# A change to a kernel

A Trainium2 kernel in raw Bass. Each change is traced through the code before it is run; then its result is given, and at the end why.

## The inputs

From the reference program:

~~~python
D_MODEL = 1024
BATCH = 1
SEQ = 256
DEPTH = 2
GRID_W = 64
CTX_LEN = 256
HEADS_A = 4
HD_A = 64
VD_A = 2 * HD_A
WIDTH_A = HEADS_A * VD_A
HEADS_B = 4
KV_HEADS_B = 2
REP_B = HEADS_B // KV_HEADS_B
HD_B = 64
WIDTH_B = HEADS_B * HD_B
WINDOW = 128
BLOCK = 128
CONV_CH = 256
CONV_K = 31
MIX_WIDTH = WIDTH_A + WIDTH_B + CONV_CH
SEG_QA = HEADS_A * 2 * HD_A
SEG_KA = HEADS_A * 2 * HD_A
SEG_VA = HEADS_A * VD_A
SEG_QB = HEADS_B * HD_B
SEG_KB = KV_HEADS_B * HD_B
SEG_VB = KV_HEADS_B * HD_B
SEG_UC = 2 * CONV_CH
IN_WIDTH = SEG_QA + SEG_KA + SEG_VA + SEG_QB + SEG_KB + SEG_VB + SEG_UC
SPLIT_POINTS = (SEG_QA,
                SEG_QA + SEG_KA,
                SEG_QA + SEG_KA + SEG_VA,
                SEG_QA + SEG_KA + SEG_VA + SEG_QB,
                SEG_QA + SEG_KA + SEG_VA + SEG_QB + SEG_KB,
                SEG_QA + SEG_KA + SEG_VA + SEG_QB + SEG_KB + SEG_VB)
N_EXPERTS = 16
N_GROUPS = 4
EXPERTS_PER_GROUP = N_EXPERTS // N_GROUPS
TOP_K = 2
def setup_inputs(seed: int = 0) -> dict:
    key = jax.random.key(seed)
    ks = jax.random.split(key, 24)
    D = D_MODEL
    def nrm(k, shape, s):
        return jax.random.normal(k, shape, jnp.float32) * s
    return {
        'x': nrm(ks[0], (BATCH, SEQ, D), 1.0),
        'c': nrm(ks[1], (BATCH, D), 1.0),
        'ctx': nrm(ks[2], (BATCH, CTX_LEN, D), 1.0),
        'c_ctx': nrm(ks[3], (D,), 1.0),
        'w_ada': nrm(ks[4], (DEPTH, D, 6 * D), 0.5 * D ** -0.5),
        'b_ada': nrm(ks[5], (DEPTH, 6 * D), 0.02),
        'g_mix': 1.0 + nrm(ks[6], (DEPTH, D), 0.05),
        'w_in': nrm(ks[7], (DEPTH, D, IN_WIDTH), D ** -0.5),
        'diff_lambda': nrm(ks[8], (DEPTH, 4, HD_A), 0.1),
        'diff_norm_g': 1.0 + nrm(ks[9], (DEPTH, VD_A), 0.05),
        'attn_sink': nrm(ks[10], (DEPTH, HEADS_B), 0.5),
        'conv_w': nrm(ks[11], (DEPTH, CONV_K, CONV_CH), CONV_K ** -0.5),
        'conv_b': nrm(ks[12], (DEPTH, CONV_CH), 0.02),
        'conv_ln_g': 1.0 + nrm(ks[13], (DEPTH, CONV_CH), 0.05),
        'conv_ln_b': nrm(ks[14], (DEPTH, CONV_CH), 0.02),
        'w_out': nrm(ks[15], (DEPTH, MIX_WIDTH, D), MIX_WIDTH ** -0.5),
        'g_ffn': 1.0 + nrm(ks[16], (DEPTH, D), 0.05),
        'router_w': nrm(ks[17], (D, N_EXPERTS), D ** -0.5),
        'router_bias': nrm(ks[18], (N_EXPERTS,), 0.01),
        'w1': nrm(ks[19], (DEPTH, N_EXPERTS, D, EXPERT_FF), D ** -0.5),
        'w3': nrm(ks[20], (DEPTH, N_EXPERTS, D, EXPERT_FF), D ** -0.5),
        'w2': nrm(ks[21], (DEPTH, N_EXPERTS, EXPERT_FF, D), EXPERT_FF ** -0.5),
        'g_final': 1.0 + nrm(ks[22], (D,), 0.05),
    }
def setup_inputs(seed=0):
    import zlib
    import numpy as np
    out = dict(_drawn_inputs(seed))
    spreads = {}
    factors = {'diff_lambda': 2.881,
     'attn_sink': 25.563,
     'conv_b': 6.345,
     'conv_ln_g': 3.389,
     'conv_ln_b': 8.0,
     'diff_norm_g': 3.422}
    for name, (base, spread) in spreads.items():
        noise = np.random.default_rng([zlib.crc32(name.encode()), seed]).standard_normal(out[name].shape)
        drawn = base * np.exp(spread * noise) if base else spread * noise
        out[name] = jnp.asarray(drawn.astype(out[name].dtype))
    for name, factor in factors.items():
        out[name] = (out[name] * factor).astype(out[name].dtype)
    return out
~~~

## The kernel

This version passes the check below. Parts that the changes do not touch are left out, as marked.

~~~python
import itertools
import math
from contextlib import ExitStack
import concourse.bass as bass
import numpy as np
from concourse import mybir
P = 128
D = 1024
KD = D // P
S_LAT = 256
S_CTX = 256
TOK = S_LAT + S_CTX
TILES = TOK // P
DEPTH = 2
# ... lines 15 to 23 left out
SLOT = 32
SLOT_BITS = SLOT.bit_length() - 1
NG = P // SLOT
NW = D // NG
NCF = E_F // P
BMAX = 2 * TOK // SLOT + E_N
CB = BMAX + 4
PEEL = 4
# ... lines 32 to 36 left out
CHUNK = 512
QUADS = 6 * D // CHUNK // 4
OUT_N = D // CHUNK
RING = 6
HT_HOME, AREA_HOME, SPLIT_HOME, SPARE_HOME, LATE_HOME = range(RING, RING + 5)
HOMES = RING + 5
# ... lines 43 to 51 left out
C_SLOT = C_TOK + TILES
C_COL = C_SLOT + P
# ... lines 54 to 112 left out
def bank_plan():
    uses, plan, turn = [0] * 8, {}, {}
    def put(key, banks=range(8), bank=None):
        if bank is None:
            name = tuple(banks)
            bank = name[turn.get(name, 0) % len(name)]
            turn[name] = turn.get(name, 0) + 1
        plan[key] = (bank, uses[bank])
        uses[bank] += 1
    put(("c",), bank=0)
    for l in range(DEPTH):
        nq = TILES if l == 0 else 2
# ... lines 125 to 167 left out
        for step in attention_steps(l):
# ... lines 169 to 183 left out
            elif step[0] == "F":
                put(("modf", 1, 2), (4, 5))
            elif step[0] == "B":
                put(("lb", 1), (4, 5))
            else:
                put(("MA", l, step[1]), (4, 5))
        for step in route_steps(l):
            if step[0] == "W":
                put(("wo", l) + step[1:])
            elif step[0] == "T":
                for h in range(2):
                    put(("h2T", l, step[1], h))
            else:
# ... lines 197 to 202 stand in the diff
def ring_plan():
    uses, order, front, experts = [0] * HOMES, list(range(RING)), [], []
    for l in range(DEPTH):
        row, names = {}, front_units(l)
        for n, name in enumerate(names):
            x = order[n % RING]
            row[name] = (x, uses[x])
            uses[x] += 1
        front.append(row)
        turn = [order[(len(names) + n) % RING] for n in range(RING)]
        if l == 0:
            turn += [HT_HOME, LATE_HOME, AREA_HOME, SPLIT_HOME, SPARE_HOME]
        else:
            turn += [HT_HOME, AREA_HOME, SPARE_HOME, LATE_HOME, SPLIT_HOME]
        row, last = [], {}
# ... lines 218 to 235 left out
    last = {j[0]: j for j in in_jobs(l)}
# ... lines 237 to 262 left out
    nq = units[-1][0] + 1
# ... lines 264 to 300 left out
    nq = TILES if l == 0 else 2
# ... lines 302 to 305 left out
def hybrid_moe_kernel(nc, A):
# ... lines 307 to 310 left out
    with ctx:
        def sb(name, shape, dt=fp32):
# ... lines 313 to 315 left out
        def sems(name, n):
            return [sem(f"{name}_{k}") for k in range(n)]
# ... lines 318 to 338 left out
        late = sb("late", [P, 6, CHUNK])
# ... lines 340 to 352 left out
        area = sb("area", [P, AW])
        at = [0]
        def cut(width, start=None):
            if start is not None:
                at[0] = start
            piece = area[:, at[0]:at[0] + width]
            at[0] += width
            assert at[0] <= AW, at[0]
            return piece
# ... lines 362 to 364 left out
        G = cut(2 * TOK).rearrange("p (c t) -> p c t", c=2)
# ... lines 366 to 394 left out
        H2 = cut(TILES * D, 3 * D).rearrange("p (t d) -> p t d", t=TILES)
        at[0] += 2 * D
        HTR_AT = at[0]
# ... lines 398 to 414 left out
        rkf = cut(2 * TILES).rearrange("p (k t) -> p k t", k=2)
# ... lines 416 to 424 left out
        TG = cut(CB).bitcast(i32)
        TS = cut(CB).bitcast(i32)
        TW = cut(CB)
        TK = cut(CB)
        gidx = [cut(1).bitcast(i32) for _ in range(2)]
        sidx = [cut(1).bitcast(i32) for _ in range(2)]
        xg = cut(2 * NW)
        xs = cut(NW)
        YM_AT = at[0]
        xT = cut(NW, 0)
        sg = cut(P)
        gg = cut(P)
        gT = cut(P)
        ym = cut(2 * NW)
        oht = cut(S_LAT)
        G0 = [cut(NW) for _ in range(2)]
        ROWS0 = cut(S_LAT)
        ymx = cut(NW)
        gb = cut(NW)
        of_cond = [cut(CB) for _ in range(2)]
        EX_AT = max(at[0], 2816)
# ... lines 446 to 451 stand in the diff
        piece_step = HTR_AT - EX_AT
        assert EX_AT + UNIT // 2 <= U7_AT and HTR_AT + UNIT // 2 <= R_AT and EX_AT + 2 * piece_step <= AW
        assert EX_AT >= 2 * D and U7_AT >= 9 * D // 2
        YL = cut(TILES * D, U7_AT).rearrange("p (t d) -> p t d", t=TILES)
        YA = [YL[:, 0], YL[:, 1], gate[:, 0], gate[:, 1]]
        YB = [YL[:, 2], YL[:, 3], area[:, 7 * D // 2:9 * D // 2], area[:, HTR_AT + D:HTR_AT + 2 * D]]
        GFIN = area[:, AW - NW - D:AW - NW]
        G4 = area[:, AW - NW:AW]
        SQ = [area[:, c:c + D] for c in range(HTR_AT, HTR_AT + TILES * D, D)]
        SQ[1] = YA[1]
        ROWS1 = area[:, AW - UNIT // 2:AW - UNIT // 2 + S_LAT]
        assert YM_AT <= AW - UNIT // 2 and UNIT // 2 >= S_LAT + NW + D
        ps = ctx.enter_context(nc.psum_tensor("ps", [P, 8, CHUNK], fp32))
        modD = nc.dram_tensor("mod_rows", [DEPTH, 2, 6 * D], fp32).ap()
        h2D = [nc.dram_tensor(f"h2_rows_{l}", [routed(l), D], fp32).ap() for l in range(DEPTH)]
        yD = nc.dram_tensor("expert_rows", [2 * TOK, D], fp32).ap()
        full = sems("bank_full", 8)
        evict = sems("bank_evicted", 8)
        ring_full = sems("ring_full", HOMES)
        ring_free = sems("ring_free", HOMES)
# ... lines 472 to 480 left out
        phase = sem("phase")
        c_in = sem("c_in")
        bias_in = sems("bias_in", 3)
        mod_sb = sem("mod_rows_made")
        mod_out = {(l, q): sem(f"mod_rows_stored_{l}_{q}") for l in range(DEPTH) for q in (1, 2)}
        ss_done = sem("squares_summed")
        rs_done = sem("rstd_made")
        y_done = sem("normed")
# ... lines 489 to 491 left out
        u_done = sems("logits_scaled", DEPTH)
        sig_done = sems("logit_exps", DEPTH)
# ... lines 494 to 502 left out
        nm_done = sems("negmax", DEPTH)
        pr_done = sems("probs", DEPTH)
        o_ss = sems("head_squares", DEPTH)
        o_rs = sems("head_rstd", DEPTH)
        o_done = sems("heads_normed", DEPTH)
        gate_in = sems("gate_in", DEPTH)
        gate2_in = sem("ffn_gate_in")
        bc_in = sems("ffn_rows_in", DEPTH)
        bc_done = sems("ffn_scale_made", DEPTH)
        x_add = sems("residual_added", DEPTH)
        ss2 = sems("squares2", DEPTH)
        rs2 = sems("rstd2", DEPTH)
        h2_done = sems("h2_made", DEPTH)
        h2_out = sems("h2_stored", DEPTH)
        m_done = sem("choices_made")
# ... lines 518 to 523 stand in the diff
        xt_rdy = sems("xT_copied", DEPTH)
        gt_rdy = sems("gT_copied", DEPTH)
        w13_full = sems("w13_product", DEPTH)
        si_rdy = sems("silu_made", DEPTH)
        g_rdy = sems("hidden_made", DEPTH)
        w2_full = sems("w2_product", DEPTH)
        y_rdy = sems("y_copied", DEPTH)
        scat = sems("y_scattered", 2)
        dve_passed = sem("dve_waits_passed")
        y_zero = sem("latent_y_zeroed")
        y_in = sems("y_in", TILES)
        ya_in = sems("first_choice_y_in", TILES)
        act_passed = sem("act_waits_passed")
        comb = sems("y_added", DEPTH)
        pool_chain = sem("pool_chain")
        gidx_set = sems("gather_rows_set", DEPTH)
# ... lines 540 to 542 left out
        pool_passed = sem("pool_waits_passed")
# ... lines 544 to 546 left out
        def bank(key):
            return ps[:, PLAN[key][0], :]
        def claim(pe, key):
            b, u = PLAN[key]
            if u:
                pe.wait_ge(evict[b], u)
        def made(ins, key):
            ins.then_inc(full[PLAN[key][0]], 1)
        def wait_made(e, key):
            b, u = PLAN[key]
            e.wait_ge(full[b], u + 1)
        def taken(ins, key):
            ins.then_inc(evict[PLAN[key][0]], 1)
# ... lines 560 to 562 left out
        def barrier(e, n):
            e.drain().then_inc(phase, 1)
            e.wait_ge(phase, 4 * n)
        def hold(e, semaphore, value, passed):
            e.wait_ge(semaphore, value)
            e.sem_inc(passed, 1)
        def bar(l, k):
            return 2 * l + {2: 1, 5: 2, 6: 2}[k]
# ... lines 571 to 576 left out
        IN_COL = {"qa": 0, "ka": 1, "va": 2, "b": 3, "uc": 4}
        FRONT, EXPERTS = ring_plan()
        def pieces(l, x):
            def rows(piece):
                return piece.rearrange("p (r n) -> p r n", n=CHUNK)
            if x < RING:
                return [ring[:, x]]
            if x == HT_HOME:
                return [HT[:]]
            if x == AREA_HOME:
                return [rows(area[:, U7_AT:U7_AT + UNIT])]
            if x == SPLIT_HOME:
                return [rows(area[:, EX_AT + a * piece_step:EX_AT + a * piece_step + UNIT // 2]) for a in range(2)]
            if x == LATE_HOME:
                return [late[:], rows(cst[:, C_TRI:C_TRI + 2 * CHUNK])]
            if l == DEPTH - 1:
                return [rows(XG[:, 2:TILES + 2].rearrange("p t d -> p (t d)"))]
            return [rows(gate.rearrange("p c d -> p (c d)")), rows(area[:, AW - UNIT // 2:AW])]
# ... lines 595 to 599 left out
        def home(l, n):
            return EXPERTS[l][n][0]
        def landed(e, l, n):
            x, u = EXPERTS[l][n]
            before = sum(16 * len(pieces(m, x)) for m in range(l + 1) for y, _ in EXPERTS[m][:n + 1 if m == l else None] if y == x)
            e.wait_ge(ring_full[x], before + 16 * sum(y == x for m in range(l + 1) for y, _ in FRONT[m].values()))
# ... lines 606 to 611 left out
        def arrived(e, l, n):
            e.wait_ge(ring_full[slot(l, n)], 16 * (use(l, n) + 1))
# ... lines 614 to 624 left out
        w2_v = A["w2"].rearrange("l e (p k) n -> l e p k n", p=P)
        y_v = yD.rearrange("(k t p) d -> p t k d", k=2, p=P)
        block = ctx.enter_context(nc.Block())
        @block.sync
        def _(sp):
            def load(l, n, src):
                if use(l, n):
                    sp.wait_ge(ring_free[slot(l, n)], use(l, n))
                dst = unit_of_ada(slot(l, n)) if n[0] == "ada" else ring[:, slot(l, n)]
                sp.dma_start(dst, src).then_inc(ring_full[slot(l, n)], 16)
            sp.dma_start(X[:, 0:2], A["x"].rearrange("b (t p) d -> p (b t) d", p=P)).then_inc(x_in, 16)
            sp.dma_start(X[:, 2:4], A["ctx"].rearrange("b (t p) d -> p (b t) d", p=P)).then_inc(x_in, 16)
            for l in range(DEPTH):
                names = front_units(l)
                if l == 0:
# ... lines 640 to 646 stand in the diff
                    elif name[0] == "ada":
                        q, j = divmod(name[2], 4)
                        src = w_ada_v[name[1], :, 2 * j:2 * j + 2, q * 4 * CHUNK:(q + 1) * 4 * CHUNK]
                    elif name[0] == "out":
                        src = w_out_v[l, :, :, name[1] * CHUNK:(name[1] + 1) * CHUNK]
                    else:
                        src = w_in_v[l, :, :, IN_COL[name[0]] * CHUNK:(IN_COL[name[0]] + 1) * CHUNK]
                    load(l, name, src)
                    if l and name == names[0]:
                        x, u = max((y for y in EXPERTS[0] if y[0] == LATE_HOME), key=lambda y: y[1])
                        sp.wait_ge(ring_free[x], u + 1)
                        sp.dma_start(cst[:, C_TRI:C_TRI + 2 * CHUNK], A["cst"][:, C_TRI:C_TRI + 2 * CHUNK]).then_inc(cst2_in, 16)
                    if l and name == names[1]:
                        x, u = max((y for y in EXPERTS[0] if y[0] == AREA_HOME), key=lambda y: y[1])
                        sp.wait_ge(ring_free[x], u + 1)
                        sp.wait_ge(nb_ready, l)
                        even = sp.value_load(nb[0:1, E_N + 4:E_N + 5], min_val=16 * (E_N // 2 - 1), max_val=16 * BMAX)
                        odd = sp.value_load(nb[0:1, E_N + 5:E_N + 6], min_val=16 * (E_N // 2 - 1), max_val=16 * BMAX)
                        hold(sp, scat[0], even, sp_passed)
                        hold(sp, scat[1], odd, sp_passed)
                        for i in range(2):
                            sp.dma_start(YA[i], y_v[:, i, 0]).then_inc(ya_in[i], 16)
                            sp.dma_start(YB[i], y_v[:, i, 1]).then_inc(y_in[i], 16)
                    if l == 0 and name == ("half", 1, 1):
                        sp.dma_start(rows_in[:, late_rows], A["rows"][:, late_rows]).then_inc(par2_in, 16)
                        sp.dma_start(cst[:, late_cst], A["cst"][:, late_cst]).then_inc(cst2_in, 16)
                if l == 0:
                    zeros = A["cst"][:, C_ZERO:C_ZERO + P].unsqueeze(1).to_broadcast([P, D // P, P])
# ... lines 675 to 680 stand in the diff
                    if n >= RING:
                        landed(sp, l, n - 2)
                    if first and n == 3 and l == 0:
                        sp.wait_ge(h2_done[l], TILES)
                    if first and x == HT_HOME:
                        sp.wait_ge(x_add[l], routed(l) // P)
                        if l:
                            for j in range(NG):
                                c0 = 5 * D + j * NW
                                sp.dma_start(G4[SLOT * j:SLOT * (j + 1)], modD[l, 0:1, c0:c0 + NW].broadcast_to([SLOT, NW])).then_inc(gate2_in, 16)
                            sp.dma_start(GFIN, A["g_final"].rearrange("(a n) -> a n", a=1).broadcast_to([P, D])).then_inc(fin_g, 16)
                            sp.dma_start(ROWS1, A["cst"][:, C_W:C_ALL]).then_inc(gate2_in, 16)
                    if first and x == LATE_HOME:
                        sp.wait_ge(oh_done[l], 1)
# ... lines 695 to 709 stand in the diff
        @block.gpsimd
        def _(pool):
            g = nc.gpsimd
            chain = [0]
            def link(ins):
                chain[0] += 1
# ... lines 716 to 723 left out
            def pass_barrier(n):
                pool.sem_inc(phase, 1)
                pool.wait_ge(phase, 4 * n)
            def load_bias(n):
                l_, q = MODS[n]
                if n == 0:
                    for h in range(2):
                        for w in range(2):
                            for c in range(4):
                                col = w * D + h * CHUNK + c * P
                                pool.dma_start(bias0[32 * c:32 * c + 32, h * NW + w * P:h * NW + (w + 1) * P],
                                               A["b_ada"][0:1, col:col + P].broadcast_to([32, P])).then_inc(bias_in[0], 16)
                    return
                for j in range(4):
                    col = (4 * q + j) * CHUNK
                    pool.dma_start(bias_of(n)[32 * j:32 * j + 32, :],
                                   A["b_ada"][l_:l_ + 1, col:col + CHUNK].broadcast_to([32, CHUNK])).then_inc(bias_in[n % 3], 16)
            def store_mod(n):
                l_, q = MODS[n]
                for j in range(4):
                    col = (4 * q + j) * CHUNK
                    pool.dma_start(modD[l_, :, col:col + CHUNK], mst_of(MODS[n])[32 * j:32 * j + 2, :]).then_inc(mod_out[MODS[n]], 16)
            def load_ffn_rows(l):
                if l == 0:
                    x, u = EXPERTS[l][3]
                    pool.wait_ge(ring_free[x], u)
                for cnd in range(2 if l == 0 else 1):
                    for v in range(2):
                        pool.dma_start(ffn_rows(l, cnd)[:, v], modD[l, cnd:cnd + 1, (3 + v) * D:(4 + v) * D].broadcast_to([P, D])).then_inc(bc_in[l], 16)
                pool.dma_start(ffn_gain(l), A["g_ffn"][l:l + 1, :].broadcast_to([P, D])).then_inc(bc_in[l], 16)
            for l in range(DEPTH):
# ... lines 755 to 758 left out
                if l == 0:
                    for i in range(TILES):
                        pool.wait_ge(ss_done, i + 1)
                        rsqrt(rstd[:, i:i + 1], ss[:, i:i + 1], ms[:, i:i + 1], D).then_inc(rs_done, 1)
# ... lines 763 to 775 left out
                pass_barrier(bar(l, 2))
# ... lines 777 to 780 left out
                for cnd in range(conds):
                    pool.dma_start(gate[:, cnd], modD[l, cnd:cnd + 1, 2 * D:3 * D].broadcast_to([P, D])).then_inc(gate_in[l], 16)
# ... lines 783 to 794 left out
                for i in range(nq):
                    pool.wait_ge(ss2[l], i + 1)
                    rsqrt(rstd[:, i:i + 1], ss[:, i:i + 1], ms[:, i:i + 1], D).then_inc(rs2[l], 1)
                link(g.memset(xg[:], 0.0))
                pool.wait_ge(pl_done, l + 1)
                pool.wait_ge(h2_out[l], 16 * nq)
# ... lines 801 to 808 stand in the diff
                    else:
                        g.tensor_copy(at_, TG[:, bass.ds(n, 1)]).then_inc(gidx_set[l], 1)
                        hold(pool, gidx_set[l], made_ + 1, pool_passed)
                    pool.indirect_dma_start(xg[:, r * NW:(r + 1) * NW], None, h2_rows, bass.IndirectOffsetOnAxis(ap=at_, axis=0),
                                            bounds_check=routed(l) * NG - 1, oob_is_err=False).then_inc(gath[l][r], 16)
                def scatter(m, r):
                    if not isinstance(m, int):
                        hold(pool, scat[r], pool.snap(sent) * 8, pool_passed)
                    g.tensor_copy(sidx[r], TS[:, bass.ds(m, 1)]).then_inc(sidx_set, 1)
                    hold(pool, sidx_set, m + 1, pool_passed)
# ... lines 819 to 825 stand in the diff
                    for r in range(2):
                        gather(PEEL + r, r, r)
                    made = pool.alloc_register("pool_gathers")
                    pool.reg_mov(made, 2)
                    with pool.Fori(PEEL // 2 + 1, pairs) as i:
                        for r in range(2):
                            gather(2 * i + r, r, pool.snap(made) + r)
                        pool.reg_add(made, made, 2)
                    for i in range(nq):
                        pool.wait_ge(ss_done, TILES * (l + 1) + i + 1)
                        rsqrt(rstd[:, i:i + 1], ss[:, i:i + 1], ms[:, i:i + 1], D).then_inc(rs_done, 1)
                    barrier(pool, bar(l, 6))
# ... lines 838 to 840 left out
                for r in range(2):
                    gather(PEEL + r, r, r)
                    scatter(r, r)
                landed_odd = pool.value_load(nb[0:1, E_N + 2:E_N + 3], min_val=16 * (E_N // 2), max_val=16 * BMAX)
                sent = pool.alloc_register(f"pool_blocks_{l}")
                pool.reg_mov(sent, 2)
                with pool.Fori(PEEL // 2 + 1, pairs) as i:
                    for r in range(2):
                        gather(2 * i + r, r, pool.snap(sent) + r)
                        scatter(pool.snap(sent) + r, r)
                    pool.reg_add(sent, sent, 2)
                for r in range(2):
                    scatter(pool.snap(sent) + r, r)
# ... lines 854 to 865 stand in the diff
            s = nc.scalar
            act.dma_start(CR[0:8, :], A["c"].rearrange("b (r n) -> (b r) n", n=P)).then_inc(c_in, 16)
            act.dma_start(CR[8:16, :], A["c_ctx"].rearrange("(r n) -> r n", n=P)).then_inc(c_in, 16)
            act.dma_start(ident, A["cst"][:, C_ID:C_ID + P]).then_inc(cst_in, 16)
            act.dma_start(PR, A["rows"][:, 0:P]).then_inc(par_in, 16)
            act.wait_ge(c_in, 32)
            s.activation(CRS[0:16, :], CR[0:16, :], ACT.Silu).then_inc(c_silu, 1)
            def third(l, i):
                act.wait_ge(comb[l], i + 1)
                s.activation(SQ[i], X[:, i], ACT.Square, accum_out=ss[:, i:i + 1]).then_inc(ss_done, 1)
            for l in range(DEPTH):
# ... lines 877 to 911 left out
                def copy_T(job):
# ... lines 913 to 915 left out
                    src = bank(key).rearrange("p (b t) -> p b t", b=4)
# ... lines 917 to 968 left out
                barrier(act, bar(l, 2))
# ... lines 970 to 1005 left out
                def second(i):
                    act.wait_ge(x_add[l], i + 1)
                    s.activation(H2[:, i], X[:, i], ACT.Square, accum_out=ss[:, i:i + 1]).then_inc(ss2[l], 1)
# ... lines 1009 to 1018 left out
                def store_h2(i):
                    act.wait_ge(h2_done[l], i + 1)
                    act.dma_start(h2D[l].rearrange("(t p) d -> t p d", p=P)[i], H2[:, i]).then_inc(h2_out[l], 16)
# ... lines 1022 to 1041 left out
                if l == DEPTH - 1:
                    with act.Fori(0, blocks) as b:
                        act.wait_ge(w13_full[l], b + 1)
# ... lines 1045 to 1050 left out
                    act.dma_start(out_v[:, 1, D // 2:D], X[:, 1, D // 2:D]).then_inc(stored, 16)
                    act.wait_ge(stored, 48)
                    barrier(act, bar(l, 6))
                    return
                act.wait_ge(mod_out[0, 2], 64)
                for cnd in range(2):
                    for j in range(NG):
                        c0 = 5 * D + j * NW
                        act.dma_start(G0[cnd][SLOT * j:SLOT * (j + 1)], modD[l, cnd:cnd + 1, c0:c0 + NW].broadcast_to([SLOT, NW])).then_inc(gate2_in, 16)
                act.dma_start(ROWS0, A["cst"][:, C_W:C_ALL]).then_inc(gate2_in, 16)
# ... lines 1061 to 1072 stand in the diff
        def _(dve):
            v = nc.vector
            wait_made(dve, ("c",))
            dve.wait_ge(setup, 1)
            taken(v.tensor_copy(SC[:, :, 0:2], bank(("c",))[:, 0:16].rearrange("p (c k) -> p k c", c=2)), ("c",))
            def parameters():
                wait_made(dve, ("par",))
                taken(v.tensor_copy(PC[:].rearrange("p l a -> p (l a)"), bank(("par",))[:, 0:DEPTH * ROWS_N]), ("par",))
            def conv_weights():
                wait_made(dve, ("cw",))
                taken(v.tensor_copy(CW[:].rearrange("p c k -> p (c k)"), bank(("cw",))[:, 0:2 * DEPTH * KCONV]), ("cw",))
# ... lines 1084 to 1143 left out
            def add_first(l, i):
                dve.wait_ge(ya_in[i], 16 * (l + 1))
                v.tensor_tensor(X[:, i], X[:, i], YA[i], ALU.add)
                dve.drain()
            def add_second(l, i):
                dve.wait_ge(y_in[i], 16 * (l + 1))
                return v.tensor_tensor(X[:, i], X[:, i], YB[i], ALU.add)
            def add_sums(l, i):
                x_ = X[:, i].rearrange("p (a n) -> p a n", a=NG)
                v.tensor_tensor(x_, x_, ps[:, B_SUM:B_SUM + NG, i * NW:(i + 1) * NW], ALU.add).then_inc(comb[l], 1)
            def router_rows(l):
                for cnd in range(2):
                    v.tensor_tensor(RM[:, cnd], rw, FA[:, 1, cnd].unsqueeze(2).to_broadcast([P, KD, E_N]), ALU.mult)
                    v.tensor_tensor(WM[l][:, :, cnd], rw, FA[:, 0, cnd].unsqueeze(2).to_broadcast([P, KD, E_N]), ALU.mult)
                dve.drain().then_inc(rm_done, 1)
            def logit_bias(l):
                wait_made(dve, ("lb", l))
                taken(v.tensor_copy(LB[:].rearrange("p c e -> p (c e)"), bank(("lb", l))[:, 0:2 * E_N]), ("lb", l))
            for l in range(DEPTH):
                nq = TILES if l == 0 else 2
                conds = nq // 2
                n_ln = TOK if l == 0 else S_LAT
                n_seq = conds
                def normed(t):
                    dve.wait_ge(rs_done, TILES * l + t + 1)
# ... lines 1169 to 1176 stand in the diff
                if l == 0:
                    parameters()
                def modulated(q):
                    key = ("nT", l, q)
                    wait_made(dve, key)
                    cnd, kk = q // 4, 2 * (q % 4)
# ... lines 1183 to 1185 left out
                    taken(last, key)
                if l == 0:
                    for h in range(2):
                        half_rows(h)
                        half_columns(h)
                        for q in (2 * h, 2 * h + 1):
                            modulated(q)
                else:
# ... lines 1194 to 1199 stand in the diff
                    normed(2)
                    normed(3)
                if l == 0:
                    late_parameters()
                staged = [j for j in in_jobs(l) if is_staged(j)]
                def conv_taps():
                    for k in range(KCONV):
                        for c2 in range(2):
                            src = zpad[:, c2, 0:n_seq, k:k + S_LAT]
# ... lines 1209 to 1323 left out
                barrier(dve, bar(l, 2))
# ... lines 1325 to 1374 left out
                def head_norm(i):
                    dve.wait_ge(o_rs[l], i + 1)
                    oa = O[i % 2][:, 0:512].rearrange("p (h d) -> p h d", h=4)
                    v.tensor_tensor(oa, oa, rs4[:, i % 2].unsqueeze(2).to_broadcast([P, 4, P]), ALU.mult).then_inc(o_done[l], 1)
# ... lines 1379 to 1426 left out
                def make_h2(i):
# ... lines 1428 to 1431 left out
                    v.tensor_tensor(H2[:, i], hn[:, i % 2], ffn_rows(l, cnd)[:, 0], ALU.add).then_inc(h2_done[l], 1)
# ... lines 1433 to 1454 left out
                def consts(c0, n):
                    return cst[:, c0:c0 + n].unsqueeze(1).to_broadcast([P, nq, n])
# ... lines 1457 to 1562 left out
                for k in range(2):
                    v.tensor_tensor(CO[:, k * nq:(k + 1) * nq], ji[:, k, 0:nq].unsqueeze(2).to_broadcast([P, nq, CB]), consts(C_COL, CB), ALU.is_equal)
                dve.drain()
                for k in range(2):
                    v.tensor_tensor(PO[:, k * nq:(k + 1) * nq], pi[:, k, 0:nq].unsqueeze(2).to_broadcast([P, nq, P]), consts(C_SLOT, P), ALU.is_equal)
                    for w in range(2):
                        last = v.tensor_tensor(RH[:, k * nq:(k + 1) * nq, w], CO[:, k * nq:(k + 1) * nq],
                                               PAY[:, k, 0:nq, w].unsqueeze(2).to_broadcast([P, nq, CB]), ALU.mult)
                    last.then_inc(oh_done[l], 1)
                v.tensor_scalar(nb[:, E_N + 4:E_N + 6], nbi[:, 1:3], 1, None, ALU.arith_shift_right)
# ... lines 1573 to 1578 stand in the diff
                v.tensor_scalar(TS[:], bank(key)[:, 0:CB], float(NG), cst[:, C_Q:C_Q + 1], ALU.mult, ALU.add)
                taken(v.tensor_copy(TW[:], bank(key)[:, CB:2 * CB]), key)
                dve.drain()
                v.tensor_scalar(TG[:], TS[:], NG * NO_ROW + NG * routed(l) - 1, None, ALU.bitwise_and)
                dve.drain().then_inc(pl_done, 1)
                dve.drain().then_inc(nb_ready, 1)
                if l == DEPTH - 1:
                    v.tensor_copy(TK, TG[:])
                    v.memset(oht, 0.0)
                    v.memset(ym[:, 0:NW], 0.0)
                    dve.drain().then_inc(y_rdy[l], 1)
                def latent_columns():
                    v.tensor_copy(TK, TG[:])
                    v.tensor_scalar(gb[:, 0:CB], cst[:, C_COL:C_COL + CB], off[:, E_N - 1:E_N], -1.0, ALU.subtract, ALU.is_ge)
                    v.memset(oht, 0.0)
                    v.memset(ymx, 0.0)
                    dve.drain()
                    v.tensor_scalar(of_cond[0], TK, float(NG * S_LAT), None, ALU.is_lt)
                    v.tensor_scalar(of_cond[1], TK, float(NG * S_LAT), None, ALU.is_ge)
                    dve.drain()
                    v.tensor_tensor(gb[:, 0:CB], gb[:, 0:CB], of_cond[0], ALU.mult)
                    dve.drain()
                    v.scalar_tensor_tensor(TS[:], gb[:, 0:CB], float(NG * NO_ROW), TS[:], ALU.mult, ALU.add)
# ... lines 1602 to 1616 stand in the diff
                    dve.drain().then_inc(xs_rdy[l], 1)
                def copy_y(m, summed=False):
                    if l < DEPTH - 1:
                        v.tensor_scalar(gb, G0[0], of_cond[0][:, bass.ds(m, 1)], None, ALU.mult)
                        dve.drain()
                        v.scalar_tensor_tensor(gb, G0[1], of_cond[1][:, bass.ds(m, 1)], gb, ALU.mult, ALU.add)
                        dve.drain()
                    hold(dve, w2_full[l], m + 1, dve_passed)
                    if l == DEPTH - 1:
                        v.tensor_scalar(oht, ROWS1, TK[:, bass.ds(m, 1)], None, ALU.is_equal)
                        v.tensor_tensor(ym[:, 0:NW], ps[:, B_W2, 0:NW], G4, ALU.mult)
                        dve.drain().then_inc(y_rdy[l], 1)
                        return
                    if isinstance(m, int):
                        if m >= 2:
                            dve.wait_ge(scat[m % 2], 16 * (m // 2))
# ... lines 1633 to 1636 left out
                    if summed:
                        v.tensor_scalar(oht, ROWS0, TK[:, bass.ds(m, 1)], None, ALU.is_equal)
                        v.tensor_tensor(ymx, ps[:, B_W2, 0:NW], gb, ALU.mult)
                        v.tensor_tensor(dst, ps[:, B_W2, 0:NW], gb, ALU.mult)
                        dve.drain().then_inc(y_rdy[l], 1)
                        return
                    v.tensor_tensor(dst, ps[:, B_W2, 0:NW], gb, ALU.mult).then_inc(y_rdy[l], 1)
                def step(b, m=None):
                    turn_x(b + 1)
                    hold(dve, si_rdy[l], b + 1, dve_passed)
                    v.scalar_tensor_tensor(gg, sg, TW[:, bass.ds(b, 1)], ps[:, B_W13, P:2 * P], ALU.mult, ALU.mult).then_inc(g_rdy[l], 1)
                    if not isinstance(b, int) or b:
                        copy_y(b - 1 if m is None else m, m is not None)
# ... lines 1650 to 1658 stand in the diff
                    last_at = dve.value_load(nb[0:1, E_N + 3:E_N + 4], min_val=E_N - 1, max_val=BMAX)
                dve.wait_ge(gate2_in, 16 * (2 * NG + 1) + 16 * (NG + 1) * l)
                for b in range(PEEL):
                    step(b)
                copied = dve.alloc_register(f"dve_blocks_{l}")
                dve.reg_mov(copied, PEEL - 1)
                if l < DEPTH - 1:
                    with dve.Fori(PEEL, last_at) as b:
# ... lines 1667 to 1676 left out
                if l == DEPTH - 1:
# ... lines 1678 to 1685 left out
                    barrier(dve, bar(l, 6))
                    return
                dve.drain().then_inc(y_rdy[l], 1)
                dve.drain().then_inc(phase, 1)
# ... lines 1690 to 1699 left out
                dve.wait_ge(phase, 4 * bar(l, 5))
        @block.tensor
        def _(pe):
            t_ = nc.tensor
            def mm(out, lhsT, rhs, first, last_):
                return t_.matmul(out, lhsT, rhs, start=first, stop=last_)
# ... lines 1706 to 1739 left out
            def ada_part(l, q, k):
                key = ("ada", l, q)
                row = 1 if l and q else 0
# ... lines 1743 to 1749 left out
                if k == KD - 1:
                    made(last, key)
                    pe.drain().then_inc(ring_free[x], 1)
                elif k % 2:
                    last.then_inc(ring_free[x], 1)
# ... lines 1755 to 1757 left out
            def ada_half(h):
                key = ("ada", 0, 0, h)
                claim(pe, key)
                for w in range(2):
# ... lines 1762 to 1766 left out
                    if w == 0:
                        last.then_inc(ring_free[x], 1)
                made(last, key)
                pe.drain().then_inc(ring_free[x], 1)
# ... lines 1771 to 1777 left out
            for l in range(DEPTH):
# ... lines 1779 to 1812 left out
                def channel_sums(name):
# ... lines 1814 to 1818 left out
                    src = acc if name == "mu" else G
# ... lines 1820 to 1849 left out
                for x_, job in enumerate(jobs):
# ... lines 1851 to 1853 left out
                    if l == 0 and seg == "uc":
# ... lines 1855 to 1857 left out
                        pe.drain().then_inc(ring_free[slot(l, (seg,))], 1)
# ... lines 1859 to 1883 left out
                    if x_ == len(jobs) - 1 or jobs[x_ + 1][0] != seg:
                        pe.drain().then_inc(ring_free[slot(l, (seg,))], 1)
# ... lines 1886 to 1905 left out
                barrier(pe, bar(l, 2))
# ... lines 1907 to 1998 left out
                for st_ in route_steps(l):
                    if st_[0] == "W":
                        for k in range(KD):
                            out_part(*st_[1:], k)
                        pe.drain().then_inc(ring_free[slot(l, ("out", st_[2]))], 1)
# ... lines 2004 to 2009 left out
                claim(pe, key)
                out = bank(key)[:, 0:nq * E_N]
                mm(out, tri, MM[:, 0:nq].rearrange("p t e -> p (t e)"), True, False)
                pe.wait_ge(m_done, 2 * l + 2)
                mm(out, ones, PM[:, 0:nq].rearrange("p t e -> p (t e)"), False, True)
                made(mm(bank(key)[:, TILES * E_N:(TILES + 1) * E_N], ones, PM[:, nq], True, True), key)
                key = ("tb", l)
                claim(pe, key)
                for a in range(2 * nq):
                    if a % nq == 0:
# ... lines 2020 to 2025 stand in the diff
                    made(mm(ps[:, B_SUM + j], cst[rows, C_ZERO:C_ZERO + P], cst[rows, C_I16:C_I16 + CHUNK], True, False), ("sum", l, j))
                def add_rows(b, stop=False):
                    pe.wait_ge(y_rdy[l], b)
                    for i in range(S_LAT // P):
                        for j in range(NG):
                            rows = slice(SLOT * j, SLOT * (j + 1))
                            last = mm(ps[:, B_SUM + j, i * NW:(i + 1) * NW], oht[rows, i * P:(i + 1) * P], (ymx if l < DEPTH - 1 else ym)[rows, 0:NW], False, stop and i == S_LAT // P - 1)
# ... lines 2033 to 2036 left out
                def w2_product(b, n, arrive=False, free=()):
# ... lines 2038 to 2041 left out
                    for k in range(NCF):
                        lhsT = gT[:, k * SLOT:(k + 1) * SLOT]
                        for j in range(NG):
                            last = mm(ps[SLOT * j:SLOT * (j + 1), B_W2, 0:NW], lhsT, unit_row(l, n, 2 * k + j // 2)[:, j % 2 * NW:(j % 2 + 1) * NW], k == 0, k == NCF - 1)
                            if k * NG + j < len(free):
                                last.then_inc(ring_free[free[k * NG + j]], 1)
# ... lines 2048 to 2050 left out
                def step(e, down, arrive=False, free=(), release=None):
# ... lines 2052 to 2054 left out
                    pe.wait_ge(xt_rdy[l], b + 1)
                    for k in range(KD):
# ... lines 2057 to 2060 left out
                        for j in range(NG):
                            last = mm(ps[SLOT * j:SLOT * (j + 1), B_W13, 0:NW], lhsT, unit_row(l, n, 2 * k_in + j // 2)[:, j % 2 * NW:(j % 2 + 1) * NW], k == 0, k == KD - 1)
                            if k * NG + j < len(free):
                                last.then_inc(ring_free[free[k * NG + j]], 1)
                    last.then_inc(w13_full[l], 1)
                    if down >= 0:
# ... lines 2067 to 2069 left out
                        if release is not None:
                            pe.drain().then_inc(ring_free[release], 1)
# ... lines 2072 to 2091 left out
                if l == DEPTH - 1:
                    barrier(pe, bar(l, 6))
                else:
                    pe.drain().then_inc(ring_free[home(l, 3 * last_e + 2)], 1)
                    barrier(pe, bar(l, 5))
_NAMES = ["x", "c", "ctx", "c_ctx", "w_ada", "b_ada", "w_in", "w_out", "g_ffn", "w2", "g_final"]
def kernel(**inputs):
# ... lines 2099 to 2101 left out
    arrays, A = {}, {}
    for name in _NAMES:
        a = np.ascontiguousarray(inputs[name])
        arrays[f"in_{name}"] = a
        A[name] = nc.dram_tensor(f"in_{name}", a.shape, mybir.dt.from_np(a.dtype), kind="ExternalInput").ap()
    arrays["in_w13"] = up_weights(inputs)
    A["w13"] = nc.dram_tensor("in_w13", arrays["in_w13"].shape, mybir.dt.float32, kind="ExternalInput").ap()
    arrays["in_cst"] = constants(inputs)
    arrays["in_rows"] = parameter_rows(inputs)
    A["rows"] = nc.dram_tensor("in_rows", arrays["in_rows"].shape, mybir.dt.float32, kind="ExternalInput").ap()
    A["cst"] = nc.dram_tensor("in_cst", arrays["in_cst"].shape, mybir.dt.float32, kind="ExternalInput").ap()
    A["out"] = nc.dram_tensor("out", (1, S_LAT, D), mybir.dt.float32, kind="ExternalOutput").ap()
    hybrid_moe_kernel(nc, A)
    return run_bass_kernel_spmd(nc, [arrays], core_ids=[0]).results[0]["out"]
~~~

## The check

Each version is built for the chip and then run in the instruction-level simulator with its race detector on. The run must end, and the outputs must be finite and agree with the reference within bounds. A version can fail by a data race, a semaphore race, a deadlock, NaN or inf, wrong values, a read of memory that it has not written, or a refusal by the build. The simulator fills memory that was never written with NaN and refuses most reads of bytes that still belong to an earlier tile.

## Change 1, to the kernel above

~~~diff
--- before.py
+++ after.py
@@ -197,6 +197,7 @@
                 put(("rt", l, step[1]))
         put(("rk", l), bank=0)
         put(("tb", l), bank=1)
+        put(("x0", l), bank=0)
         for j in range(NG):
             put(("sum", l, j), bank=B_SUM + j)
     return plan, uses
@@ -446,6 +447,7 @@
         PO = cut(2 * TILES * P, 0).rearrange("p (a s) -> p a s", s=P)
         CO = cut(2 * TILES * CB).rearrange("p (a c) -> p a c", c=CB)
         RH = cut(2 * TILES * 2 * CB).rearrange("p (a w c) -> p a w c", w=2, c=CB)
+        XO = cut(2 * TILES * SLOT).rearrange("p (k t s) -> p k t s", k=2, s=SLOT)
         assert at[0] <= EX_AT
         UNIT = KD * CHUNK
         U7_AT = HTR_AT - UNIT
@@ -518,6 +520,7 @@
         pl_done = sem("slots_made")
         oh_done = sems("slot_choices_made", DEPTH)
         nb_ready = sem("counts_ready")
+        x0_oh = sems("first_block_choices_made", DEPTH)
         gath = [sems(f"tokens_gathered_{l}", 2) for l in range(DEPTH)]
         sums_full = sem("token_sums_made")
         xs_rdy = sems("tokens_copied", DEPTH)
@@ -640,7 +643,12 @@
                     names.insert(2, names.pop(names.index(("uc",))))
                 for name in names:
                     if l and name == ("ada", LATE[0], 4 * LATE[1] + 2):
-                        sp.wait_ge(y_in[1], 16 * l)
+                        x, u = max((y for y in EXPERTS[0] if y[0] == SPARE_HOME), key=lambda y: y[1])
+                        sp.wait_ge(ring_free[x], u + 1)
+                        sp.wait_ge(phase, 4 * bar(l - 1, 5))
+                        for i in range(2, TILES):
+                            sp.dma_start(YA[i], y_v[:, i, 0]).then_inc(ya_in[i], 16)
+                            sp.dma_start(YB[i], y_v[:, i, 1]).then_inc(y_in[i], 16)
                     if name[0] == "half":
                         h, w = name[1:]
                         src = w_ada_v[0, :, :, w * D + h * CHUNK:w * D + (h + 1) * CHUNK]
@@ -675,6 +683,10 @@
                     for i in range(2):
                         for k in range(2):
                             sp.dma_start(y_v[:, i, k].rearrange("p (a n) -> p a n", n=P), zeros).then_inc(y_zero, 16)
+                ahead = [n for n in range(HOMES) if home(l, n) == LATE_HOME][0]
+                if EXPERTS[l][ahead][1]:
+                    sp.wait_ge(ring_free[LATE_HOME], EXPERTS[l][ahead][1])
+                sp.dma_start(late[:], (A["w13"][l, ahead // 3, ahead % 3] if ahead % 3 < 2 else w2_v[l, ahead // 3].rearrange("p k (h n) -> p (k h) n", n=CHUNK))[:, 0:late.shape[1]]).then_inc(ring_full[LATE_HOME], 16)
                 for n in range(3 * E_N):
                     x, u = EXPERTS[l][n]
                     first = n < HOMES
@@ -695,15 +707,17 @@
                     if first and (x == SPLIT_HOME or x == AREA_HOME and l == 0):
                         sp.wait_ge(pl_done, l + 1)
                         sp.wait_ge(h2_out[l], 16 * (routed(l) // P))
-                        sp.wait_ge(gath[l][0], 16)
+                        sp.wait_ge(xt_rdy[l], 1)
+                        sp.wait_ge(gath[l][1], 16)
                     if first and x == SPARE_HOME and l:
                         sp.wait_ge(h2_done[l], routed(l) // P)
                     if u:
                         sp.wait_ge(ring_free[x], u)
                     src = A["w13"][l, n // 3, n % 3] if n % 3 < 2 else w2_v[l, n // 3].rearrange("p k (h n) -> p (k h) n", n=CHUNK)
                     row = 0
-                    for piece in pieces(l, x):
-                        sp.dma_start(piece, src[:, row:row + piece.shape[1]]).then_inc(ring_full[x], 16)
+                    for k, piece in enumerate(pieces(l, x)):
+                        if n != ahead or k:
+                            sp.dma_start(piece, src[:, row:row + piece.shape[1]]).then_inc(ring_full[x], 16)
                         row += piece.shape[1]
             sp.wait_ge(fin_o, 3)
             sp.dma_start(out_v[:, 1, 0:D // 2], X[:, 1, 0:D // 2]).then_inc(stored, 16)
@@ -801,8 +815,8 @@
                 h2_rows = h2D[l].rearrange("t (q n) -> (t q) n", q=NG)
                 y_rows = yD.rearrange("t (q n) -> (t q) n", q=NG)
                 def gather(n, r, made_=0):
-                    if not isinstance(n, int) or n >= 2:
-                        hold(pool, xs_rdy[l], n - 1, pool_passed)
+                    if not isinstance(n, int) or n >= 3:
+                        hold(pool, xs_rdy[l], n - 2, pool_passed)
                     at_ = gidx[r]
                     if isinstance(n, int) and n < PEEL:
                         at_ = TG[:, n:n + 1]
@@ -819,7 +833,7 @@
                     hold(pool, y_rdy[l], m + 2, pool_passed)
                     pool.indirect_dma_start(y_rows, bass.IndirectOffsetOnAxis(ap=sidx[r], axis=0), ym[:, r * NW:(r + 1) * NW], None,
                                             bounds_check=2 * routed(l) * NG - 1, oob_is_err=False).then_inc(scat[r], 16)
-                for n in range(PEEL):
+                for n in range(1, PEEL):
                     gather(n, n % 2)
                 pairs = pool.value_load(nb[0:1, E_N + 1:E_N + 2], min_val=PEEL, max_val=BMAX // 2 + 2)
                 if l == DEPTH - 1:
@@ -854,12 +868,12 @@
                 hold(pool, scat[0], pool.snap(sent) * 8 + 16, pool_passed)
                 hold(pool, scat[1], landed_odd, pool_passed)
                 pool.sem_inc(phase, 1)
-                hold(pool, scat[1], pool.snap(sent) * 8 + 16, pool_passed)
-                pool.wait_ge(phase, 4 * bar(l, 5))
                 for i in range(nq):
                     pool.wait_ge(ss_done, TILES * (l + 1) + i + 1)
                     rsqrt(rstd[:, i:i + 1], ss[:, i:i + 1], ms[:, i:i + 1], D).then_inc(rs_done, 1)
                     if i == 1:
+                        hold(pool, scat[1], pool.snap(sent) * 8 + 16, pool_passed)
+                        pool.wait_ge(phase, 4 * bar(l, 5))
                         load_bias(MODS.index(LATE))
         @block.scalar
         def _(act):
@@ -1061,12 +1075,7 @@
                 with act.Fori(0, blocks) as b:
                     act.wait_ge(w13_full[l], b + 1)
                     s.activation(sg, ps[:, B_W13, 0:P], ACT.Silu).then_inc(si_rdy[l], 1)
-                barrier(act, bar(l, 5))
-                x, u = max((y for y in EXPERTS[l] if y[0] == SPARE_HOME), key=lambda y: y[1])
-                act.wait_ge(ring_free[x], u + 1)
-                for i in range(2, nq):
-                    act.dma_start(YA[i], y_v[:, i, 0]).then_inc(ya_in[i], 16)
-                    act.dma_start(YB[i], y_v[:, i, 1]).then_inc(y_in[i], 16)
+                act.drain().then_inc(phase, 1)
                 for i in range(2):
                     third(l, i)
         @block.vector
@@ -1169,8 +1178,6 @@
                     v.tensor_scalar(YS[:, t], X[:, t], rstd[:, t:t + 1], None, ALU.mult).then_inc(y_done, 1)
                 normed(0)
                 normed(1)
-                if l:
-                    add_first(l - 1, 2)
                 if l == 0:
                     normed(2)
                     normed(3)
@@ -1194,6 +1201,7 @@
                     for q in (0, 2):
                         modulated(q)
                 if l:
+                    add_first(l - 1, 2)
                     add_second(l - 1, 2).then_inc(comb[l - 1], 1)
                     add_first(l - 1, 3)
                     add_second(l - 1, 3).then_inc(comb[l - 1], 1)
@@ -1573,6 +1581,10 @@
                 v.tensor_tensor(nb[:, E_N + 2:E_N + 3], nb[:, E_N:E_N + 1], nb[:, E_N + 1:E_N + 2], ALU.subtract)
                 dve.drain()
                 v.tensor_scalar(nb[:, E_N + 2:E_N + 3], nb[:, E_N + 2:E_N + 3], 16.0, 16.0, ALU.mult, ALU.add)
+                for k in range(2):
+                    v.tensor_tensor(XO[:, k, 0:nq], rkf[:, k, 0:nq].unsqueeze(2).to_broadcast([P, nq, SLOT]), consts(C_COL, SLOT), ALU.is_equal)
+                dve.drain()
+                v.tensor_tensor(XO[:, 0, 0:nq], XO[:, 0, 0:nq], XO[:, 1, 0:nq], ALU.add).then_inc(x0_oh[l], 1)
                 v.tensor_scalar(nb[:, E_N + 4:E_N + 6], nb[:, E_N + 4:E_N + 6], 16.0, None, ALU.mult)
                 key = ("tb", l)
                 wait_made(dve, key)
@@ -1602,15 +1614,14 @@
                     dve.drain().then_inc(y_rdy[l], 1)
                 blocks = dve.value_load(nb[0:1, E_N:E_N + 1], min_val=E_N, max_val=BMAX)
                 def turn_x(n):
-                    if not isinstance(n, int) or n:
-                        hold(dve, w13_full[l], n, dve_passed)
+                    hold(dve, w13_full[l], n, dve_passed)
                     v.transpose(xT, xs).then_inc(xt_rdy[l], 1)
                 def copy_x(n):
                     if isinstance(n, int):
-                        dve.wait_ge(gath[l][n % 2], 16 * (n // 2) + 16)
+                        dve.wait_ge(gath[l][n % 2], 16 * ((n + 1) // 2))
                         at_ = n % 2 * NW
                     else:
-                        hold(dve, gath[l][0], 16 * ((n + 2) // 2), dve_passed)
+                        hold(dve, gath[l][0], 16 * (n // 2), dve_passed)
                         hold(dve, gath[l][1], 16 * ((n + 1) // 2), dve_passed)
                         at_ = n % 2 * NW
                     v.tensor_copy(xs, xg[:, bass.ds(at_, NW)])
@@ -1650,9 +1661,9 @@
                     dve.drain()
                     v.transpose(gT, gg).then_inc(gt_rdy[l], 1)
                     copy_x(b + 2)
-                copy_x(0)
-                turn_x(0)
-                dve.drain()
+                wait_made(dve, ("x0", l))
+                taken(v.transpose(xT, bank(("x0", l))[:, 0:NW]), ("x0", l))
+                dve.drain().then_inc(xt_rdy[l], 1)
                 copy_x(1)
                 if l < DEPTH - 1:
                     latent_columns()
@@ -2020,6 +2031,13 @@
                         pe.wait_ge(oh_done[l], 1 + a // nq)
                     last = mm(bank(key)[:, 0:2 * CB], PO[:, a], RH[:, a].rearrange("p w c -> p (w c)"), a == 0, a == 2 * nq - 1)
                 made(last, key)
+                key = ("x0", l)
+                pe.wait_ge(x0_oh[l], 1)
+                claim(pe, key)
+                for t in range(nq):
+                    for j in range(NG):
+                        last = mm(bank(key)[SLOT * j:SLOT * (j + 1), 0:NW], XO[:, 0, t], H2[:, t, j * NW:(j + 1) * NW], t == 0, t == nq - 1)
+                made(last, key)
                 for j in range(NG):
                     claim(pe, ("sum", l, j))
                     rows = slice(SLOT * j, SLOT * (j + 1))
~~~

### Trace

1. Hunks in order.
- `bank_plan`: new use of bank 0, ("x0", l), after rk and tb.
- `XO`: new view of area after `RH`.
- `x0_oh`: new semaphores.
- SP, layer 1 front: `y_in[1]` wait replaced by SPARE, `phase` waits and the four YA/YB loads for tiles 2, 3.
- SP: first piece of the LATE_HOME unit (`late`) loaded before the expert loop, then skipped inside it.
- SP: SPLIT/AREA loads wait `xt_rdy` 1 and `gath[1]` 16 instead of `gath[0]` 16.
- Pool: gathers start at 1, wait n-2; the last `scat[1]` hold and the phase wait move after tile 1's rsqrt.
- ACT: barrier becomes a drain with increment; its loads go.
- DVE: `add_first(…, 2)` moves down; XO is built; `copy_x` counts shift; block 0 is transposed from PSUM.
- PE: x0 matmuls.

2. Space of XO. BMAX = 1024/32+16 = 48, CB = 52. PO 0..1024, CO ..1440, RH ..2272, XO 2272..2528. EX_AT is at least 2816, so `assert at[0] <= EX_AT` holds. The later layout from 0: xT ..256, sg 384, gg 512, gT 640, ym 1152, oht 1408, G0 1920, ROWS0 2176, ymx 2432, gb 2688, of_cond 2792. XO lies under ymx and gb only. Are these written while PE still reads XO? Both are first written in `latent_columns()`, which follows `wait_made(dve, ("x0", l))`. The G0 and ROWS0 DMAs end at 2176, below XO. In layer 1 the early memsets touch 640..896 and 1152..1408. No overlap.

3. H2 is newly read by PE. H2 is 3072..7168. SPLIT pieces are 2816..4864 and 9216..11264; AREA is 5120..9216. Could a weight load overwrite H2 under the x0 matmuls? `sp.wait_ge(xt_rdy[l], 1)` comes after DVE has seen x0 made. In layer 1 AREA has no such wait, but H2 tiles 0, 1 end at 5120. That closes both layers.

4. Values of x0. Output partition 32j+s receives H2 columns j*256.. of the token in slot s. The gather used row NG*token+q on partition group q (`float(NG), cst[:, C_Q…]`), the same layout. Empty slots give zero. Start flags: t == 0 per quadrant j; the Trainium skill's PSUM page has first_mm clear one bank over the written quadrants only, so the four groups do not disturb one another. M is 32, at column tiles 0/32/64/96, N 256: legal. The transpose reads one PSUM fp32 operand on VectorE and writes SBUF: allowed for that engine. `rkf` is filled in unprinted lines; whether it is the global 0-based slot cannot be shown. The SLOT_BITS split into ji and pi is consistent with it.

5. Constants. XO reads C_COL after `oh_done`, and LATE_HOME overwrites cst from C_TRI once oh_done is 1. Is C_COL in that range? `latent_columns` in the unchanged code reads C_COL later still with no wait on that load, and the version passes, so C_COL is outside.

6. Bank 0. `claim` waits for rk's eviction. DVE takes x0 on its transpose, and the drain raises `xt_rdy` to 1. PE's first block step waits `xt_rdy` 1, so even if B_W13 is bank 0, its write comes after. DVE builds XO before waiting on tb; PE does tb, then x0. No cycle.

7. Gather counts. Gathers 1, 2, 3, 4, 5 bring gath[1]=16, gath[0]=16, gath[1]=32, gath[0]=32, gath[1]=48. `16 * ((n + 1) // 2)` asks copy 1:16, 2:16, 3:32, 4:32, 5:48. Loop form at n=6: gath[0] 48, gath[1] 48; at n=7: 48 and 64. Exact. `xs_rdy` after copy n is n; gather n overwrites the half of copy n-2 and waits n-2. Gather 2 has nothing to wait for except the linked memset. The last trip shifts both sides by one, so the end still matches. `turn_x(1)` waits w13_full 1 before overwriting xT.

8. SP's `gath[1]` ≥ 16: can gather 3 meet it in place of gather 1? Gather 3 waits xs_rdy 1, which follows the wait for gather 1. No.

9. The early LATE load. Pieces per use stay two, 16+16; `landed` asks for both. Row bookkeeping still advances by 6 for the skipped piece. Layer 0 use count is 0; layer 1 waits `ring_free[LATE_HOME]` for all layer 0 uses. Layer 0's last `landed` value cannot be met by the early load, since that load follows the release. The printed lines use `late` only as a weight home; an alias in unprinted lines (`ffn_gain`, `ffn_rows`) cannot be excluded.

10. SP's YA/YB loads. YA[2], YA[3] are gate (SPARE, layer 0), YB[2] 3584..4608 and YB[3] 10240..11264 lie in SPLIT. SP waits the last SPARE release and phase 8. Phase 8 contains PE's last barrier increment, so SPLIT is free; Pool's increment follows `scat[0]` and `landed_odd`, so the rows are in DRAM. The SP block at names[1] precedes this if the LATE unit stands later in the list.

11. Does that phase wait stall something? PE, DVE, ACT and Pool each increment without needing the stalled load: Pool before its moved hold, ACT after its loop. If the name is among the first units, its slot comes free from experts. The list is not printed, but LATE's bias load at tile 1 places it early. DVE then passes `modulated` before `add_first(…, 2)`, which depends on these loads only.

12. ACT no longer waits for phase 8. `third(0, 0)` writes SQ[0], 9216..10240, inside SPLIT piece 1. Can PE still be reading weights there? ACT waits comb 1; `add_sums` reads the B_SUM banks, finished by PE's stopping `add_rows`, which comes after the products of the last expert's blocks. The Trainium skill's TensorE page says matmuls complete in program order. So those reads are over, provided the unprinted DVE lines wait for the sums, as reading them requires. SQ[1] is YA[1], read before comb 2. SQ[2], SQ[3] follow comb 3, 4, past phase 8.

13. Phase itself: can an increment towards 12 meet a wait for 8? ACT's next increment needs layer 1 PE work, after PE's own wait. SP's wait precedes the loads that comb 3 needs, so all later increments follow it.

14. Pool's move: rsqrt 0, 1 write rstd columns whose layer 0 readers finished long before comb. The hold and wait still precede `load_bias`. ym is not overwritten before: DVE's `scat` waits are unchanged, and layer 1 writers run after phase 8 and PE work. Pool's dummy odd scatter may still read low area then; that was equally unheld by its phase increment before, and Pool now waits for it later, though only Pool did so and tile 2's rstd still needs it.

15. Weighing: counts, banks and overlaps close. The riskiest access is PE's read of H2 against SPLIT/AREA loads, closed by `sp.wait_ge(xt_rdy[l], 1)`. What remains are unprinted facts: other uses of `late`, and the meaning of `rkf`. The forecast is a pass, with a race on `late` as the main alternative.

Verdict before the run: it passes the check (chance of passing: 75 in 100).

### Result

The version failed with a data race.

~~~text
RaceCondition: Single-core race (core 0)
WRITE(area) without proper synchronization with prior op READ(area) that updates y_scattered_1 to 320, but this WRITE only waited on y_scattered_1 >= 304. The prior op is SDMA packets on SWDGE queue 0 (qPoolDynamic) engines 0,1,2,3,4,5,6,7,8,9,10,11,12,13,14,15 (#123 on engine 0).
Prior Instruction I-844 :  PL DMACopy out=[dt.float32@expert_rows_set:[[256, 4096], [1, 256]]] in=[dt.float32@area_set+896:[[15736, 128], [1, 256]], dt.int32@area_set+12674:[[15736, 128], [1, 1]], R[Pool_val_4095_842]] queue=qPoolDynamic mode=Copy oob_is_err=False cce_op=AluOpType.bypass single_packet=False ant_dge_precooked=False  update:S[y_scattered_1]+=16
Current Instruction I-2857 : DVE TensorScalarPtr wait:S[rstd_made]>=5 out=[dt.float32@area_set:[[15736, 128], [1, 1024]]] in=[dt.float32@XG_set:[[6144, 128], [1, 1024]], dt.float32@rstd_set:[[4, 128], [1, 1]]] op0=AluOpType.mult reverse0=False op1=AluOpType.bypass reverse1=False apply_transpose=False is_tensor_scalar_addr=False is_scalar_tensor_tensor=False is_tensor_tensor_scan=False negate_second_output=False  update:S[normed]++1
~~~

## Trying a fix

The pending read is Pool's scatter I-844 from `area` 896, the odd half of `ym` (640 to 1152), bringing `scat[1]` to 320. The racing write is I-2857, layer 1's `normed(0)`, on `area` 0 to 1024. It waits `rs_done` >= 5, tile 0's rsqrt, and only 304 is known of `scat[1]`. `sent` * 8 + 16 = 320 gives `sent` 38; 304 is `landed_odd`. So Pool's phase increment omits the last, dummy odd scatter. The hold for it formerly preceded rsqrt 0; the change put it after rsqrt 1. Step 14 dismissed this read, but `normed(0)` and `normed(1)` both overlap it. Both need that hold before rsqrt 0. Moving it there, after the phase increment, delays no barrier; the phase wait may stay late, since DVE has its own.

~~~diff
--- before.py
+++ after.py
@@ -869,9 +869,9 @@
                 hold(pool, scat[1], landed_odd, pool_passed)
                 pool.sem_inc(phase, 1)
+                hold(pool, scat[1], pool.snap(sent) * 8 + 16, pool_passed)
                 for i in range(nq):
                     pool.wait_ge(ss_done, TILES * (l + 1) + i + 1)
                     rsqrt(rstd[:, i:i + 1], ss[:, i:i + 1], ms[:, i:i + 1], D).then_inc(rs_done, 1)
                     if i == 1:
-                        hold(pool, scat[1], pool.snap(sent) * 8 + 16, pool_passed)
                         pool.wait_ge(phase, 4 * bar(l, 5))
                         load_bias(MODS.index(LATE))
~~~

With the hold ahead of the loop, every layer 0 `rs_done` increment in that loop follows `scat[1]` reaching its full count, so `normed(0)` and `normed(1)` are ordered after the read of `ym`. The hold waits only for a scatter already issued, so no cycle or new count arises. A second fault may lie later in layer 1, in the moved YA/YB loads or the early fill of `late`, which this stop hid. A pass is likelier. Chance of passing: 75 in 100.

The patched version passed the check.

The run confirms the order: every `rs_done` increment of that loop now follows the last odd scatter. The simulator passed it; the patched version was not run on a chip. It gives up one overlap: the rsqrt of tiles 0 and 1 wait for that scatter again, while the phase wait stays late. "Both need that hold before rsqrt 0" is too strong: a wait by DVE itself for the full count of `scat[1]` before `normed(0)` would order both writes too. That `normed(1)` overlaps is likely only, since the line placing `YS` is left out.

## Why change 1 failed

The deciding rule comes from the message: a write on another engine needs a wait that covers the read in flight. The Trainium skill's DMA page agrees that only the full increment shows completion. Before the change, the first `rs_done` increment of the loop carried that fact to DVE. Chip harm is unclear: the scatter lies past `landed_odd`, so `bounds_check` likely drops its rows, but the lines setting them are partly unprinted.

The trace in hindsight. Step 14 went wrong where it closed its own doubt with "equally unheld by its phase increment before". The phase increment was never the protection; DVE was protected through `dve.wait_ge(rs_done, TILES * l + t + 1)`. "Layer 1 writers run after phase 8 and PE work" holds for `normed(0)`, but neither covers the last odd scatter, so "ym is not overwritten before" is false. `ym` at 640 to 1152 was already in step 2, and `YS` was never placed. Step 15's "counts, banks and overlaps close" is false for the same reason.

Step 12 is incomplete too. `SQ[3]` spans 12288 to 13312, and the message puts the scatter's index column at 12674. In the failing version phase 8 does not cover that scatter, so `third(0, 3)` likely races with the index read; the checker stopped earlier, so no run showed it. The patched version orders this as well: `third(0, 3)` waits for `comb` 4, which DVE raises after `normed(0)`, and that now follows the hold.

To carry over. When a DMA completion wait is moved past instructions that raise a semaphore, list every engine that waits on that semaphore, directly or through another one, and has no other wait for that completion. Compare what each one then writes with the data and the index operands that the DMA in flight reads, and what it then reads or writes with the bytes that the DMA writes.
